# A change to a kernel

A Trainium2 kernel in raw Bass for eight cores. Each change is traced through the code before it is run; then its result is given, and at the end why.

## The inputs

From the reference program:

~~~python
D_MODEL = 2048
BATCH = 2
SEQ = 4096
DEPTH = 1
DEC_BATCH = 8
DEC_SEQ = 64
PAST_LEN = 4096
N_HEADS = 8
HEAD_DIM = 128
ATTN_W = N_HEADS * HEAD_DIM
CONV_CH = D_MODEL - ATTN_W
CONV_WIDTH = 3
IN_COLS = 3 * ATTN_W + 3 * CONV_CH
D_FF = ((8 * D_MODEL + 3 * 256 - 1) // (3 * 256)) * 256
QBLOCK = 128
EPS = 1e-6
def setup_inputs(seed: int = 0) -> dict:
    key = jax.random.key(seed)
    ks = jax.random.split(key, 20)
    f32 = jnp.float32
    nrm = lambda k, shape, s: jax.random.normal(k, shape, f32) * s
    return {
        "x_prompt": nrm(ks[0], (BATCH, SEQ, D_MODEL), 1.0),
        "x_sample": nrm(ks[1], (DEC_BATCH, DEC_SEQ, D_MODEL), 1.0),
        "cache_k": nrm(ks[2], (DEPTH, DEC_BATCH, PAST_LEN, N_HEADS, HEAD_DIM), 1.0),
        "cache_v": nrm(ks[3], (DEPTH, DEC_BATCH, PAST_LEN, N_HEADS, HEAD_DIM), 1.0),
        "state_conv": nrm(ks[4], (DEPTH, DEC_BATCH, CONV_WIDTH - 1, CONV_CH), 1.0),
        "g_norm1": 1.0 + nrm(ks[5], (DEPTH, D_MODEL), 0.01),
        "w_in": nrm(ks[6], (DEPTH, D_MODEL, IN_COLS), D_MODEL ** -0.5),
        "g_q": 1.0 + nrm(ks[7], (DEPTH, HEAD_DIM), 0.01),
        "g_k": 1.0 + nrm(ks[8], (DEPTH, HEAD_DIM), 0.01),
        "conv_w": nrm(ks[9], (DEPTH, CONV_WIDTH, CONV_CH), CONV_WIDTH ** -0.5),
        "g_attn_out": 1.0 + nrm(ks[10], (DEPTH, ATTN_W), 0.01),
        "g_conv_out": 1.0 + nrm(ks[11], (DEPTH, CONV_CH), 0.01),
        "w_out": nrm(ks[12], (DEPTH, D_MODEL, D_MODEL), D_MODEL ** -0.5),
        "g_norm2": 1.0 + nrm(ks[13], (DEPTH, D_MODEL), 0.01),
        "w_gate": nrm(ks[14], (DEPTH, D_MODEL, D_FF), D_MODEL ** -0.5),
        "w_up": nrm(ks[15], (DEPTH, D_MODEL, D_FF), D_MODEL ** -0.5),
        "w_down": nrm(ks[16], (DEPTH, D_FF, D_MODEL), D_FF ** -0.5),
    }
~~~

## The kernel

This version passes the check below. Parts that the changes do not touch are left out, as marked.

~~~python
import contextlib
import numpy as np
import ml_dtypes
import concourse.bass as bass
import concourse.mybir as mybir
from concourse.bass_utils import run_bass_kernel_spmd
F32 = mybir.dt.float32
BF = mybir.dt.bfloat16
AF = mybir.ActivationFunctionType
ALU = mybir.AluOpType
EPS = 1e-6
NEG = -30000.0
D = 2048
DFF = 5632
NOWN = 1088
NCV = 8 * 130 + 64
class Chain:
    def __init__(self, eng, sem):
        self.eng, self.sem, self.n = eng, sem, 0
    def step(self, ins):
        self.n += 1
        ins.then_inc(self.sem, 1)
    def settle(self):
        if self.n:
            self.eng.wait_ge(self.sem, self.n)
def build():
# ... lines 27 to 44 left out
    w_in_v = d["w_in"].rearrange("(kc p) n -> p kc n", p=128)
    with contextlib.ExitStack() as es:
        uid = [0]
        def sem(name, stack=None):
            uid[0] += 1
            return (stack or es).enter_context(nc.semaphore(f"{name}_{uid[0]}"))
        def sb(name, shape, dt, stack=None):
            uid[0] += 1
            return (stack or es).enter_context(nc.sbuf_tensor(f"{name}_{uid[0]}", list(shape), dt))
        def ps(name, shape, dt, stack):
            uid[0] += 1
            return stack.enter_context(nc.psum_tensor(f"{name}_{uid[0]}", list(shape), dt))
        identb = sb("identb", [128, 128], BF); negTb = sb("negTb", [128, 128], BF); negUb = sb("negUb", [128, 128], BF)
        maskpb = sb("maskpb", [128, 256], BF); masksb = sb("masksb", [128, 1024], BF); onesb = sb("onesbs", [128, 1], BF)
        gaT = sb("gaTs", [128, 8], F32); gcT = sb("gcTs", [128, 8], F32)
        cwT = sb("cwTs", [128, 24], F32); scT = sb("scTs", [128, 16], F32)
        gqs = sb("gqs", [128, 128], F32); gkb = sb("gkb", [128, 128], F32)
        ssq_a = sb("ssq_a", [128, 9], F32); ssq_c = sb("ssq_c", [128, 9], F32)
        ra = sb("ra", [128, 9], F32); rc = sb("rc", [128, 9], F32)
        lna = sb("lna", [128, 9], F32); lnc = sb("lnc", [128, 9], F32)
        def tr(pe, out, in_):
            return pe.transpose(out=out, in_=in_, identity=identb[:in_.shape[0], :in_.shape[0]])
        s_c = sem("c0")
# ... lines 68 to 70 left out
        with nc.Block() as blk:
            @blk.sync
            def _(sp):
                for nm, t in consts:
                    sp.dma_start(out=t[:], in_=d[nm][:, :]).then_inc(s_c, 16)
                sp.wait_ge(s_c, 16 * len(consts))
            @blk.vector
            def _(dve):
                dve.wait_ge(s_c, 16 * len(consts))
                dve.tensor_scalar(out=gqs[:], in0=gqs[:], scalar1=float(128.0 ** -0.5), scalar2=None, op0=ALU.mult)
        mblocks = [(m, 128) for m in range(8)] + [(8, 64)]
# ... lines 82 to 108 stand in the diff
        hnT = [sb(f"hnT{i}", [128, 16, 128], BF, es) for i in range(2)]
        hblk = [sb(f"hblk{i}", [128, 16, 130], BF, es) for i in range(2)]
        ss = [sb(f"ss{i}", [128, 1], F32, es) for i in range(2)]
# ... lines 112 to 120 left out
        kst = [sb(f"kTst{i}", [128, 8, 256], BF, es) for i in range(2)]
        vst = [sb(f"vst{i}", [128, 8, 2, 128], BF, es) for i in range(2)]
# ... lines 123 to 127 left out
        SMP = 32
# ... lines 129 to 141 left out
        s_x = [sem("xa"), sem("xb")]
# ... lines 143 to 148 left out
        use_of, release = {}, []
# ... lines 150 to 170 left out
        with nc.Block() as blk:
            @blk.sync
            def _(sp):
# ... lines 174 to 178 left out
                def store(bi):
# ... lines 180 to 191 left out
                    if bi < SMP and i2 == 1:
                        P = bi // 2
# ... lines 194 to 306 left out
            def _(dve):
# ... lines 308 to 323 left out
                def norm_half(bi, kind, o, dst, hf, r0, r1, g):
                    i2 = bi % 2
                    use = use_of[bi, kind]
                    for h in range(4):
                        c = hf * 512 + h * 128
                        ins = dve.scalar_tensor_tensor(out=dst[r0:r1, c:c + 128], in0=pKV[use % 4][r0:r1, h * 128:(h + 1) * 128],
# ... lines 330 to 362 left out
            def _(pe):
# ... lines 364 to 383 left out
                for bi in range(NB):
# ... lines 385 to 407 left out
                    if queries(bi):
                        pe.wait_ge(s_kn, kn_of[bi, "q1"])
                        if q_of[bi] >= 1:
                            pe.wait_ge(s_qT, q_of[bi])
# ... lines 412 to 438 stand in the diff
                top = 8 * s + 7
                for P in range(top, -1, -1):
                    c0 = max(0, P // 2 - 4 * s) * 128
                    units.append(dict(seq=len(seqs), first=P == top, last=P == 0, c0=c0, P=P, h=h, s=s,
                                      mask=P // 2 >= 4 * s and P % 2 == 1))
                seqs.append((h, s))
        first_smp = len(units)
        for P in range(16, -1, -1):
            units.append(dict(seq=len(seqs), first=P == 16, last=P == 0, c0=0, P=P, h=None, s=2, mask=False))
        seqs.append((None, 2))
        NU, NS = len(units), len(seqs)
# ... lines 450 to 461 stand in the diff
                for h in range(8):
                    b = h % 2
                    if h >= 2:
                        sp.wait_ge(s_O, last_of[2 * (h - 2) + 1] + 1)
                    for hf in range(2):
                        sp.dma_start(out=kTh[b][:, hf * 2048:(hf + 1) * 2048],
# ... lines 468 to 501 stand in the diff
                    else:
                        for hh in range(8):
                            ins = pool.tensor_scalar(out=mixA[:, hh, 1024:1088], in0=o32[b][:, hh * 64:(hh + 1) * 64],
                                                     scalar1=gaT[:, hh:hh + 1], scalar2=None, op0=ALU.mult)
                        ins.then_inc(s_mx, 1)
                    pool.wait_ge(s_sq, sq + 1)
# ... lines 508 to 534 stand in the diff
                    if ui >= 2:
                        pe.wait_ge(s_E, ui - 1)
# ... lines 537 to 572 left out
                def output(ui):
# ... lines 574 to 588 left out
                    else:
                        c = c_of(P)
                        pe.wait_ge(s_cv[c % 5], 16 * (c // 5 + 1))
                        for m in range(2):
                            for hh in range(8):
# ... lines 594 to 625 stand in the diff
                        act.wait_ge(s_S, it + 1)
                        if it >= 4:
                            act.wait_ge(s_w, it - 3)
                        act.activation(out=ef[it % 4][:, 0:3:2, c0:512],
                                       in_=pS[it % 2][:, :, c0:512], func=AF.Exp).then_inc(s_E, 1)
                    if 0 <= it - 2 < NU:
                        ui = it - 2
                        c0 = units[ui]['c0']
# ... lines 634 to 636 left out
                        act.activation(out=rr[ui % 2][:, c0:512], in_=pR[:, c0:512], func=AF.Exp).then_inc(s_R, 1)
                    if 0 <= it - 1 < NU:
                        ui = it - 1
# ... lines 640 to 854 stand in the diff
                pool.memset(ssq_c[64:128, 8:9], 1.0).then_inc(s_one, 1)
                for nn in range(4):
                    if nn >= 2:
                        pool.wait_ge(s_C, (nn - 1) * NM)
                    for half in range(2):
                        pool.dma_start(out=wo[nn % 2][:, half * 8:(half + 1) * 8, :],
                                       in_=w_out_v[:, half * 8:(half + 1) * 8, nn * 512:(nn + 1) * 512]).then_inc(s_wo[nn % 2], 16)
            @blk.scalar
            def _(act):
                ch = Chain(act, s_as)
                act.wait_ge(s_one, 2)
                for src, ln, dst in ((ssq_a, lna, ra), (ssq_c, lnc, rc)):
                    ch.step(act.activation(out=ln[:, :], in_=src[:, :], func=AF.Ln, scale=1.0 / 1024, bias=EPS))
                    ch.settle()
                    act.activation(out=dst[:, :], in_=ln[:, :], func=AF.Exp, scale=-0.5).then_inc(s_r, 1)
            @blk.tensor
            def _(pe):
                for c, (nn, m, R) in enumerate(work):
# ... lines 873 to 883 left out
                    for kc in range(8):
                        ins = pe.matmul(pC[b][:R, :], lhsT=mixC[:, kc, m * 128:m * 128 + R], rhs=wo[nn % 2][:, 8 + kc, :],
                                        start=kc == 0, stop=kc == 7)
                    ins.then_inc(s_C, 1)
            @blk.vector
            def _(dve):
                dve.wait_ge(s_r, 2)
# ... lines 891 to 896 stand in the diff
                    dve.wait_ge(s_fA, c + 1)
                    dve.wait_ge(s_C, c + 1)
                    dve.scalar_tensor_tensor(out=xs, in0=pC[b][:R, :], scalar=rc[:R, m:m + 1], in1=xs, op0=ALU.mult,
                                             op1=ALU.add).then_inc(s_fC, 1)
def stage_norm(nc, d, sb, ps, sem, tr, x1, mblocks, dstT):
    with contextlib.ExitStack() as es:
# ... lines 903 to 911 left out
        with nc.Block() as blk:
            @blk.sync
            def _(sp):
                sp.dma_start(out=gb[:], in_=d["g2bc"][:, :]).then_inc(s_g, 16)
            @blk.scalar
            def _(act):
                ch = Chain(act, s_as)
# ... lines 919 to 977 left out
        for G in range(NG + 1):
# ... lines 979 to 987 left out
                def load_w(G):
                    wi = G % 2
                    if G >= 2:
                        pool.wait_ge(s_up, (G - 1) * NGU)
                    pool.dma_start(out=wg[wi][:, :, :], in_=wgv[:, :, G * GW:(G + 1) * GW]).then_inc(s_wg[wi], 16)
                    pool.dma_start(out=wu[wi][:, :, :], in_=wuv[:, :, G * GW:(G + 1) * GW]).then_inc(s_wu[wi], 16)
# ... lines 994 to 1066 left out
            def _(sp):
                for m, R in mblocks:
                    sp.wait_ge(s_x, (NG - 1) * NDN + 4 * m + 4)
                    if m < 8:
                        sp.dma_start(out=d["y_p"][m * 128:(m + 1) * 128, :], in_=x1[:, m, :]).then_inc(s_y, 16)
                    else:
                        sp.dma_start(out=d["y_s"][:, :], in_=x1[:64, m, :]).then_inc(s_y, 16)
                sp.wait_ge(s_y, 16 * len(mblocks))
# ... lines 1075 to 1102 left out
        gaT=np.ascontiguousarray(f(g_attn_out)[0].reshape(8, 128).T),
        gcT=np.ascontiguousarray(f(g_conv_out)[0].reshape(8, 128).T),
        cwT=np.ascontiguousarray(f(conv_w)[0].reshape(3, 8, 128).transpose(2, 1, 0).reshape(128, 24)),
# ... lines 1106 to 1118 left out
    R = res.results
# ... lines 1120 to 1134 left out
~~~

## The check

Each version is built for the chip and then run in the instruction-level simulator with its race detector on. The run must end, and the outputs must be finite and agree with the reference within bounds. A version can fail by a data race, a semaphore race, a deadlock, NaN or inf, wrong values, a read of memory that it has not written, or a refusal by the build. The simulator fills memory that was never written with NaN and refuses most reads of bytes that still belong to an earlier tile. The race detector takes semaphore waits and drains, with what follows from them, as order. Queue order serves between TensorE's matmuls and transposes, except in the row-tile case below; on another engine it does not order a compute instruction's write after an earlier compute instruction's read, whatever the distance. It also counts as data races, when nothing orders them, two engines on one PSUM bank and 32-partition quadrant, reads included; two matmuls from different row tiles of one tiling mode into one bank and quadrant; and two Pool instructions in which different Q7 cores both read or both write the same 16 partitions, the cores being counted from each operand's start partition. A wait on an engine's compute instruction covers its earlier compute instructions. Most reads of SBUF or PSUM bytes last written under another tensor's name are refused, padding included.

## Change 1, to the kernel above

~~~diff
--- before.py
+++ after.py
@@ -82,27 +82,26 @@
         tiles = [(0, 512), (512, 512), (1024, 64)]
         with contextlib.ExitStack() as esM:
             mixA = sb("mixA", [128, 8, NOWN], BF, esM)
+            mixC = sb("mixC", [128, 8, NOWN], BF, esM)
             with contextlib.ExitStack() as esQ:
                 qT = sb("qTc", [128, 8, NOWN], BF, esQ)
                 knew = sb("knew", [128, 8, 128], BF, esQ)
                 vnew = sb("vnew", [128, 1024], BF, esQ)
-                stage_a(nc, d, sb, ps, sem, tr, w_in_v, mixA, qT, knew, vnew, gqs, gkb)
-                stage_attn(nc, d, sb, ps, sem, tr, qT, knew, vnew, identb, negTb, negUb, maskpb, masksb, onesb, gaT,
-                           mixA, ssq_a)
+                stage_a(nc, d, sb, ps, sem, tr, w_in_v, mixA, mixC, qT, knew, vnew, gqs, gkb)
+                stage_mix(nc, d, sb, ps, sem, tr, w_in_v, qT, knew, vnew, identb, negTb, negUb, maskpb, masksb, onesb, gaT,
+                          mixA, ssq_a, mixC, cwT, scT, gcT, ssq_c)
             with contextlib.ExitStack() as esC:
                 x1 = sb("x1", [128, 9, D], F32, esC)
-                with contextlib.ExitStack() as esC12:
-                    mixC = sb("mixC", [128, 8, NOWN], BF, esC12)
-                    stage_conv(nc, d, sb, ps, sem, w_in_v, mixC, x1, cwT, scT, gcT, onesb, ssq_c)
-                    stage_out(nc, d, sb, ps, sem, mblocks, mixA, mixC, x1, ssq_a, ssq_c, lna, lnc, ra, rc)
+                stage_out(nc, d, sb, ps, sem, mblocks, mixA, mixC, x1, ssq_a, ssq_c, lna, lnc, ra, rc)
                 h2T = sb("h2T", [128, 16, NOWN], BF, esC)
                 stage_norm(nc, d, sb, ps, sem, tr, x1, mblocks, h2T)
                 stage_ffn(nc, d, sb, ps, sem, tiles, mblocks, h2T, x1)
     return nc
-def stage_a(nc, d, sb, ps, sem, tr, w_in_v, spare, qT, knew, vnew, gqs, gkb):
+def stage_a(nc, d, sb, ps, sem, tr, w_in_v, spare0, spare1, qT, knew, vnew, gqs, gkb):
     with contextlib.ExitStack() as es:
-        w = [sb(f"wA{i}", [128, 16, 512], BF, es) for i in range(5)]
-        w.append(spare[:, :, :].rearrange("p a b -> p (a b)")[:, 0:8192].rearrange("p (k n) -> p k n", n=512))
+        w = [sb(f"wA{i}", [128, 16, 512], BF, es) for i in range(4)]
+        for t in (spare0, spare1):
+            w.append(t[:, :, :].rearrange("p a b -> p (a b)")[:, 0:8192].rearrange("p (k n) -> p k n", n=512))
         g1b = sb("g1b", [128, D], F32, es)
         xb = [sb(f"xb{i}", [128, D], F32, es) for i in range(2)]
         hn = [sb(f"hn{i}", [128, D], BF, es) for i in range(2)]
@@ -412,27 +411,37 @@
                         for h in range(8):
                             ins = tr(pe, pQT[:, h, :R], qbf[:R, h * 128:(h + 1) * 128])
                         ins.then_inc(s_trq, 1)
-def stage_attn(nc, d, sb, ps, sem, tr, qT, knew, vnew, identb, negTb, negUb, maskpb, masksb, onesb, gaT, mixA, ssq_a):
+def stage_mix(nc, d, sb, ps, sem, tr, w_in_v, qT, knew, vnew, identb, negTb, negUb, maskpb, masksb, onesb, gaT,
+              mixA, ssq_a, mixC, cwT, scT, gcT, ssq_c):
     with contextlib.ExitStack() as es:
         kTh = [sb(f"kTh{i}", [128, 4096], BF, es) for i in range(2)]
         Vh = [sb(f"Vh{i}", [128, 16, 256], BF, es) for i in range(2)]
         kst = [sb(f"kstc{i}", [128, 2, 1024], BF, es) for i in range(2)]
-        vst = [sb(f"vstc{i}", [128, 2, 1024], BF, es) for i in range(5)]
-        kTs = [sb(f"kTs{i}", [128, 16, 128], BF, es) for i in range(2)]
+        hTo = sb("hTo", [128, 16, NCV], BF, es)
+        flat = hTo[:, :, :].rearrange("p k t -> p (k t)")
+        vst = [flat[:, i * 2048:(i + 1) * 2048].rearrange("p (m n) -> p m n", m=2) for i in range(5)]
+        kTs = [flat[:, (5 + i) * 2048:(6 + i) * 2048].rearrange("p (a b) -> p a b", b=128) for i in range(2)]
+        wc = [sb(f"wc{i}", [128, 3, 16, 128], BF, es) for i in range(2)]
+        c32 = sb("c32", [128, 390], F32, es)
+        u32 = [sb(f"u32{i}", [128, 390], F32, es) for i in range(2)]
+        t1 = sb("t1", [128, 384], F32, es)
+        oc32 = [sb(f"oc32{i}", [128, 384], F32, es) for i in range(2)]
+        osqc = sb("osqc", [128, 384], F32, es)
+        cacc = sb("cacc", [128, 1152], F32, es)
+        cpT = sb("cpT", [128, 16], F32, es); csT = sb("csT", [128, 16], F32, es)
         ef = [sb(f"ef{i}", [128, 3, 512], BF, es) for i in range(4)]
         tt = [sb(f"tt{i}", [128, 512], BF, es) for i in range(2)]
         lg = [sb(f"lg{i}", [128, 512], BF, es) for i in range(2)]
         rr = [sb(f"rr{i}", [128, 512], BF, es) for i in range(2)]
         wt = [sb(f"wt{i}", [128, 2, 512], BF, es) for i in range(3)]
         o32 = [sb(f"o32{i}", [128, 512], F32, es) for i in range(2)]
-        osq = [sb(f"osq{i}", [128, 512], F32, es) for i in range(2)]
+        osq = sb("osq", [128, 512], F32, es)
         oacc = sb("oacc", [128, 1152], F32, es)
-        osum = sb("osum", [128, 512], F32, es)
-        oh = sb("oh", [128, 1152], BF, es); ol = sb("ol", [128, 1152], BF, es)
         pS = [ps(f"pS{i}", [128, 2, 512], F32, es) for i in range(2)]
         pR = ps("pR", [128, 512], F32, es)
         pO = ps("pO", [128, 512], F32, es)
-        pC = ps("pC", [128, 16, 128], BF, es)
+        pX = [ps(f"pX{i}", [128, 512], F32, es) for i in range(2)]
+        pC = [t[:, :].bitcast(BF).rearrange("p (a b) -> p a b", b=128) for t in pX]
         units, seqs = [], []
         for h in range(8):
             for s in range(2):
@@ -450,12 +459,35 @@
         last_of = {u['seq']: ui for ui, u in enumerate(units) if u['last']}
         def c_of(P):
             return 15 - P
+        tiles = [(0, 390), (390, 390), (780, 324)]
+        work = [(g, ti) for g in range(8) for ti in range(3)]
+        order = (1, 2, 0)
+        fill, n = [0] * (NU + 3), 0
+        for it in range(first_smp):
+            if units[it]['h'] >= 1:
+                fill[it] = {0: 8, 128: 7, 256: 6, 384: 4}[units[it]['c0']]
+            if it == first_smp - 1:
+                fill[it] = 1152 - n
+            n += fill[it]
+        done, n = [], 0
+        for it in range(first_smp):
+            n += fill[it]
+            while len(done) < n // 16:
+                done.append(it)
+        at_u = [done[3 * c + 1] + 1 for c in range(24)]
+        at_o = [max(at_u[c] + 3, done[3 * c + 2] + 1) for c in range(24)]
         s_kvl = [[sem("kva0"), sem("kva1")], [sem("kvb0"), sem("kvb1")]]
         s_ck = [sem("ck0"), sem("ck1")]; s_cv = [sem(f"cv{i}") for i in range(5)]
         s_C = sem("C"); s_kTs = [sem("kTsA"), sem("kTsD")]
         s_S = sem("S"); s_E = sem("E"); s_f = sem("f"); s_T = sem("T"); s_L = sem("L"); s_tri = sem("tri"); s_R = sem("R")
         s_w = sem("w"); s_O = sem("O"); s_oc = sem("oc"); s_mx = sem("mx"); s_sq = sem("sq"); s_sum = sem("sum")
         s_hi = sem("hi"); s_M = sem("M"); s_ps = sem("ps")
+        s_h = [sem(f"hl{i}") for i in range(3)]; s_wc = [sem("wc0"), sem("wc1")]; s_G = sem("G"); s_c = sem("c32")
+        s_u = sem("u"); s_co = sem("co"); s_csq = sem("csq"); s_csum = sem("csum"); s_cs = sem("cs")
+        s_out = sem("cvo"); s_ds = sem("dsc"); s_z = sem("zc")
+        release = []
+        for c in range(24):
+            release += [(s_c, c + 1), (s_u, c + 1), (s_co, c + 1)]
         with nc.Block() as blk:
             @blk.sync
             def _(sp):
@@ -468,34 +500,59 @@
                                      in_=d["k_keep"][h, :, hf * 2048:(hf + 1) * 2048]).then_inc(s_kvl[hf][b], 16)
                         sp.dma_start(out=Vh[b][:, hf * 8:(hf + 1) * 8, :],
                                      in_=d["v_keep"][h, :, hf * 8:(hf + 1) * 8, :]).then_inc(s_kvl[hf][b], 16)
+                    if h == 0:
+                        for ti, (T0, n) in enumerate(tiles):
+                            sp.dma_start(out=hTo[:, :, T0:T0 + n], in_=d["h_keep"][:, :, T0:T0 + n]).then_inc(s_h[ti], 16)
+                sp.wait_ge(s_cs, 16)
+                sp.dma_start(out=d["conv_pT"][:, :], in_=cpT[:, :]).then_inc(s_out, 16)
+                sp.dma_start(out=d["conv_sT"][:, :], in_=csT[:, :]).then_inc(s_out, 16)
+                sp.wait_ge(s_out, 32)
             @blk.gpsimd
             def _(pool):
                 ckv = d["ck"].rearrange("(P p m) n -> P p m n", p=128, m=2)
                 cvv = d["cv"].rearrange("(P p m) n -> P p m n", p=128, m=2)
-                def load_cache(P):
-                    c = c_of(P)
+                def load_keys(c):
                     if c >= 2:
                         pool.wait_ge(s_C, c - 1)
-                    pool.dma_start(out=kst[c % 2][:, :, :], in_=ckv[P]).then_inc(s_ck[c % 2], 16)
+                    pool.dma_start(out=kst[c % 2][:, :, :], in_=ckv[15 - c]).then_inc(s_ck[c % 2], 16)
+                def load_values(c):
                     if c >= 5:
                         pool.wait_ge(s_O, first_smp + c - 3)
-                    pool.dma_start(out=vst[c % 5][:, :, :], in_=cvv[P]).then_inc(s_cv[c % 5], 16)
-                load_cache(15)
-                load_cache(14)
-                load_cache(13)
-                pool.memset(oacc[:, 1088:1152], 0.0).then_inc(s_ps, 1)
-                for sq, (h, s) in enumerate(seqs):
+                    else:
+                        pool.wait_ge(s_G, 72)
+                    pool.dma_start(out=vst[c % 5][:, :, :], in_=cvv[15 - c]).then_inc(s_cv[c % 5], 16)
+                def load_w(g):
+                    if g >= 2:
+                        pool.wait_ge(s_G, 9 * (g - 1))
+                    for j in order:
+                        c0 = 3072 + 1024 * j + g * 128
+                        pool.dma_start(out=wc[g % 2][:, j, :, :], in_=w_in_v[:, :, c0:c0 + 128]).then_inc(s_wc[g % 2], 16)
+                def conv_out(c):
+                    g, ti = work[c]
+                    b = c % 2
+                    n = 384 if ti < 2 else 320
+                    pool.wait_ge(s_co, c + 1)
+                    if ti == 2:
+                        pool.tensor_copy(out=cpT[:, 2 * g:2 * g + 2], in_=u32[b][:, 258:260]).then_inc(s_cs, 1)
+                        pool.tensor_copy(out=csT[:, 2 * g:2 * g + 2], in_=u32[b][:, 324:326]).then_inc(s_cs, 1)
+                    if c >= 1:
+                        pool.wait_ge(s_csum, c)
+                    pool.tensor_scalar(out=mixC[:, g, ti * 384:ti * 384 + n], in0=oc32[b][:, :n], scalar1=gcT[:, g:g + 1], scalar2=None,
+                                       op0=ALU.mult)
+                    pool.tensor_tensor(out=osqc[:, :n], in0=oc32[b][:, :n], in1=oc32[b][:, :n], op=ALU.mult).then_inc(s_csq, 1)
+                    pool.wait_ge(s_csq, c + 1)
+                    acc = cacc[:, ti * 384:ti * 384 + n]
+                    if g == 0:
+                        pool.tensor_copy(out=acc, in_=osqc[:, :n]).then_inc(s_csum, 1)
+                    else:
+                        pool.tensor_tensor(out=acc, in0=acc, in1=osqc[:, :n], op=ALU.add).then_inc(s_csum, 1)
+                def attn_out(sq):
+                    h, s = seqs[sq]
                     b = sq % 2
-                    if sq == NS - 2:
-                        load_cache(12)
-                        load_cache(11)
-                    if sq == NS - 1:
-                        for P in range(10, -1, -1):
-                            load_cache(P)
                     pool.wait_ge(s_oc, sq + 1)
-                    if sq >= 2:
-                        pool.wait_ge(s_sum, sq - 1)
-                    pool.tensor_tensor(out=osq[b][:, :], in0=o32[b][:, :], in1=o32[b][:, :], op=ALU.mult).then_inc(s_sq, 1)
+                    if sq >= 1:
+                        pool.wait_ge(s_sum, sq)
+                    pool.tensor_tensor(out=osq[:, :], in0=o32[b][:, :], in1=o32[b][:, :], op=ALU.mult).then_inc(s_sq, 1)
                     if h is not None:
                         pool.tensor_scalar(out=mixA[:, h, s * 512:(s + 1) * 512], in0=o32[b][:, :], scalar1=gaT[:, h:h + 1],
                                            scalar2=None, op0=ALU.mult).then_inc(s_mx, 1)
@@ -508,27 +565,53 @@
                     if h is not None:
                         acc = oacc[:, s * 512:(s + 1) * 512]
                         if h == 0:
-                            pool.tensor_copy(out=acc, in_=osq[b][:, :]).then_inc(s_sum, 1)
+                            pool.tensor_copy(out=acc, in_=osq[:, :]).then_inc(s_sum, 1)
                         else:
-                            pool.wait_ge(s_sum, sq - 1)
-                            pool.tensor_tensor(out=acc, in0=acc, in1=osq[b][:, :], op=ALU.add).then_inc(s_sum, 1)
-                    else:
-                        pool.tensor_tensor(out=osum[:, 0:256], in0=osq[b][:, 0:256], in1=osq[b][:, 256:512], op=ALU.add).then_inc(s_ps, 1)
+                            pool.tensor_tensor(out=acc, in0=acc, in1=osq[:, :], op=ALU.add).then_inc(s_sum, 1)
+                    else:
+                        pool.tensor_tensor(out=osq[:, 0:256], in0=osq[:, 0:256], in1=osq[:, 256:512], op=ALU.add).then_inc(s_ps, 1)
                         pool.wait_ge(s_ps, 2)
-                        pool.tensor_tensor(out=osum[:, 256:384], in0=osum[:, 0:128], in1=osum[:, 128:256], op=ALU.add).then_inc(s_ps, 1)
+                        pool.tensor_tensor(out=osq[:, 0:128], in0=osq[:, 0:128], in1=osq[:, 128:256], op=ALU.add).then_inc(s_ps, 1)
                         pool.wait_ge(s_ps, 3)
-                        pool.tensor_tensor(out=oacc[:, 1024:1088], in0=osum[:, 256:320], in1=osum[:, 320:384], op=ALU.add).then_inc(s_sum, 1)
+                        pool.tensor_tensor(out=oacc[:, 1024:1088], in0=osq[:, 0:64], in1=osq[:, 64:128], op=ALU.add).then_inc(s_sum, 1)
+                load_w(0)
+                load_w(1)
+                pool.memset(oacc[:, 1088:1152], 0.0).then_inc(s_ps, 1)
+                pool.memset(cacc[:, 1088:1152], 0.0).then_inc(s_z, 1)
+                for it in range(NU + 3):
+                    for c in range(24):
+                        if at_o[c] + 1 == it:
+                            conv_out(c)
+                    for g in range(2, 8):
+                        if done[9 * (g - 1) - 1] + 1 == it:
+                            load_w(g)
+                    if it == first_smp - 24:
+                        load_keys(0)
+                        load_keys(1)
+                    if it == first_smp:
+                        for c in range(5):
+                            load_values(c)
+                    if first_smp < it <= first_smp + 16:
+                        c = it - first_smp - 1
+                        if 2 <= c + 2 < 16:
+                            load_keys(c + 2)
+                        if 5 <= c < 16:
+                            load_values(c)
+                    if it >= 3 and units[it - 3]['last']:
+                        attn_out(units[it - 3]['seq'])
             @blk.tensor
             def _(pe):
                 def cache_keys(P):
                     c = c_of(P)
                     pe.wait_ge(s_ck[c % 2], 16 * (c // 2 + 1))
+                    if c == 0:
+                        pe.wait_ge(s_co, 24)
                     if c >= 1:
                         pe.wait_ge(s_kTs[0], c)
                         pe.wait_ge(s_kTs[1], c)
                     for h in range(8):
                         for m in range(2):
-                            ins = tr(pe, pC[:, 2 * h + m, :], kst[c % 2][:, m, h * 128:(h + 1) * 128])
+                            ins = tr(pe, pC[h // 4][:, 2 * (h % 4) + m, :], kst[c % 2][:, m, h * 128:(h + 1) * 128])
                     ins.then_inc(s_C, 1)
                 def scores(ui):
                     u = units[ui]; b = ui % 2; c0 = u['c0']; h = u['h']; P = u['P']
@@ -594,32 +677,54 @@
                                 ins = pe.matmul(pO[:, hh * 64:(hh + 1) * 64], lhsT=vst[c % 5][:, m, hh * 128:(hh + 1) * 128],
                                                 rhs=w[:, m, hh * 64:(hh + 1) * 64], start=False, stop=u['last'] and m == 1 and hh == 7)
                     ins.then_inc(s_O, 1)
-                cache_keys(15)
+                n_cv = [0]
+                def conv(count):
+                    for _ in range(count):
+                        k, kc = divmod(n_cv[0], 16)
+                        n_cv[0] += 1
+                        c, k3 = divmod(k, 3)
+                        g, ti = work[c]
+                        T0, n = tiles[ti]
+                        if kc == 0:
+                            if ti == 0 and k3 == 0:
+                                pe.wait_ge(s_wc[g % 2], 48 * (g // 2 + 1))
+                            if g == 0 and k3 == 0:
+                                pe.wait_ge(s_h[ti], 16)
+                            if k >= 2:
+                                pe.wait_ge(*release[k - 2])
+                        ins = pe.matmul(pX[k % 2][:, :n], lhsT=wc[g % 2][:, order[k3], kc, :], rhs=hTo[:, kc, T0:T0 + n],
+                                        start=kc == 0, stop=kc == 15)
+                        if kc == 15:
+                            ins.then_inc(s_G, 1)
                 scores(0)
                 for it in range(NU + 3):
                     if it + 1 < NU:
                         scores(it + 1)
-                        if it + 1 >= first_smp and 0 <= units[it + 1]['P'] - 1 < 15:
-                            cache_keys(units[it + 1]['P'] - 1)
-                    if 0 <= it - 3 < NU:
+                    if it - 3 >= 0:
                         output(it - 3)
+                    conv(fill[it] // 2)
+                    if it + 1 < NU and it + 1 >= first_smp and units[it + 1]['P'] >= 1:
+                        cache_keys(units[it + 1]['P'] - 1)
                     if 0 <= it - 2 < NU:
                         rest(it - 2)
+                    conv(fill[it] - fill[it] // 2)
                     if 0 <= it - 1 < NU:
                         triangle(it - 1)
-                pe.wait_ge(s_hi, 2)
-                for m in range(9):
-                    pe.matmul(pO[:, m:m + 1], lhsT=oh[:, m * 128:(m + 1) * 128], rhs=onesb[:, :], start=m == 0, stop=False)
-                    ins = pe.matmul(pO[:, m:m + 1], lhsT=ol[:, m * 128:(m + 1) * 128], rhs=onesb[:, :], start=False, stop=m == 8)
-                ins.then_inc(s_M, 1)
+                pe.wait_ge(s_hi, 4)
+                for acc, hi, lo in ((pO, ef[0], ef[1]), (pR, ef[2], ef[3])):
+                    hi = hi[:, :, :].rearrange("p a b -> p (a b)")
+                    lo = lo[:, :, :].rearrange("p a b -> p (a b)")
+                    for m in range(9):
+                        pe.matmul(acc[:, m:m + 1], lhsT=hi[:, m * 128:(m + 1) * 128], rhs=onesb[:, :], start=m == 0, stop=False)
+                        ins = pe.matmul(acc[:, m:m + 1], lhsT=lo[:, m * 128:(m + 1) * 128], rhs=onesb[:, :], start=False, stop=m == 8)
+                    ins.then_inc(s_M, 1)
             @blk.scalar
             def _(act):
                 def move_cache(c):
                     act.wait_ge(s_C, c + 1)
                     if c >= 2:
                         act.wait_ge(s_S, first_smp + c)
-                    act.activation(out=kTs[c % 2][:, 0:8, :], in_=pC[:, 0:8, :], func=AF.Copy).then_inc(s_kTs[0], 1)
-                move_cache(0)
+                    act.activation(out=kTs[c % 2][:, 0:8, :], in_=pC[0][:, :, :], func=AF.Copy).then_inc(s_kTs[0], 1)
                 for it in range(NU + 2):
                     if it < NU:
                         u = units[it]; c0 = u['c0']
@@ -640,215 +745,134 @@
                         c0 = units[ui]['c0']
                         act.wait_ge(s_T, ui + 1)
                         act.activation(out=lg[ui % 2][:, c0:512], in_=tt[ui % 2][:, c0:512], func=AF.Ln, bias=1.0).then_inc(s_L, 1)
-                    if it + 1 < NU and it + 1 >= first_smp and 0 <= units[it + 1]['P'] - 1 < 15:
+                    for c in range(24):
+                        if done[3 * c] == it:
+                            n = tiles[work[c][1]][1]
+                            act.wait_ge(s_G, 3 * c + 1)
+                            if c >= 1:
+                                act.wait_ge(s_u, c)
+                            act.activation(out=c32[:, :n], in_=pX[(3 * c) % 2][:, :n], func=AF.Copy).then_inc(s_c, 1)
+                    if it + 1 < NU and it + 1 >= first_smp and units[it + 1]['P'] >= 1:
                         move_cache(c_of(units[it + 1]['P'] - 1))
             @blk.vector
             def _(dve):
+                ch = Chain(dve, s_ds)
                 def move_cache(c):
                     dve.wait_ge(s_C, c + 1)
                     if c >= 2:
                         dve.wait_ge(s_S, first_smp + c)
-                    dve.tensor_copy(out=kTs[c % 2][:, 8:16, :], in_=pC[:, 8:16, :]).then_inc(s_kTs[1], 1)
-                move_cache(0)
+                    dve.tensor_copy(out=kTs[c % 2][:, 8:16, :], in_=pC[1][:, :, :]).then_inc(s_kTs[1], 1)
+                def blocks_of(c):
+                    u = u32[c % 2]
+                    if work[c][1] < 2:
+                        return [(u[:, 0:390].rearrange("p (b t) -> p b t", t=130), t1[:, 0:384].rearrange("p (b t) -> p b t", t=128), 128)]
+                    return [(u[:, 0:260].rearrange("p (b t) -> p b t", t=130), t1[:, 0:256].rearrange("p (b t) -> p b t", t=128), 128),
+                            (u[:, 260:326].rearrange("p (b t) -> p b t", t=66), t1[:, 256:320].rearrange("p (b t) -> p b t", t=64), 64)]
+                def conv_u(c):
+                    g, ti = work[c]
+                    u, ph = u32[c % 2], pX[(3 * c + 1) % 2]
+                    dve.wait_ge(s_c, c + 1)
+                    dve.wait_ge(s_G, 3 * c + 2)
+                    if c >= 3:
+                        dve.wait_ge(s_cs, 2 * (c // 3))
+                    if ti < 2:
+                        dve.tensor_tensor(out=u[:, :390], in0=ph[:, :390], in1=c32[:, :390], op=ALU.mult).then_inc(s_u, 1)
+                    else:
+                        dve.tensor_tensor(out=u[:, 0:260], in0=ph[:, 0:260], in1=c32[:, 0:260], op=ALU.mult)
+                        dve.tensor_copy(out=u[:, 260:262], in_=scT[:, 2 * g:2 * g + 2])
+                        dve.tensor_tensor(out=u[:, 262:326], in0=ph[:, 260:324], in1=c32[:, 260:324], op=ALU.mult).then_inc(s_u, 1)
+                def conv_tap(c, tap):
+                    g, ti = work[c]
+                    w = cwT[:, 3 * g + tap:3 * g + tap + 1]
+                    if tap == 2:
+                        dve.wait_ge(s_u, c + 1)
+                    ch.settle()
+                    for U, T, n in blocks_of(c):
+                        if tap == 2:
+                            ch.step(dve.tensor_scalar(out=T, in0=U[:, :, 2:2 + n], scalar1=w, scalar2=None, op0=ALU.mult))
+                        else:
+                            ch.step(dve.scalar_tensor_tensor(out=T, in0=U[:, :, tap:tap + n], scalar=w, in1=T, op0=ALU.mult, op1=ALU.add))
+                def conv_gate(c):
+                    g, ti = work[c]
+                    o, pb = oc32[c % 2], pX[(3 * c + 2) % 2]
+                    T = blocks_of(c)[0][1]
+                    dve.wait_ge(s_G, 3 * c + 3)
+                    if c >= 2:
+                        dve.wait_ge(s_csq, c - 1)
+                    ch.settle()
+                    if ti < 2:
+                        dve.tensor_tensor(out=o[:, 0:384].rearrange("p (b t) -> p b t", t=128),
+                                          in0=pb[:, 0:390].rearrange("p (b t) -> p b t", t=130)[:, :, 2:130], in1=T,
+                                          op=ALU.mult).then_inc(s_co, 1)
+                    else:
+                        dve.tensor_tensor(out=o[:, 0:256].rearrange("p (b t) -> p b t", t=128),
+                                          in0=pb[:, 0:260].rearrange("p (b t) -> p b t", t=130)[:, :, 2:130], in1=T, op=ALU.mult)
+                        dve.tensor_tensor(out=o[:, 256:320], in0=pb[:, 260:324], in1=t1[:, 256:320], op=ALU.mult).then_inc(s_co, 1)
                 for it in range(NU + 3):
-                    if 0 <= it - 1 < NU:
-                        ui = it - 1
-                        c0 = units[ui]['c0']
-                        e = ef[ui % 4]
-                        dve.wait_ge(s_E, ui + 1)
+                    if it < NU:
+                        c0 = units[it]['c0']
+                        e = ef[it % 4]
+                        dve.wait_ge(s_E, it + 1)
                         dve.scalar_tensor_tensor(out=e[:, 1, c0:512], in0=e[:, 0, c0:512], scalar=1.0, in1=e[:, 2, c0:512],
                                                  op0=ALU.add, op1=ALU.mult).then_inc(s_f, 1)
-                        dve.wait_ge(s_f, ui + 1)
-                        if ui >= 2:
-                            dve.wait_ge(s_L, ui - 1)
-                        dve.tensor_tensor(out=tt[ui % 2][:, c0:512], in0=e[:, 0, c0:512], in1=e[:, 1, c0:512], op=ALU.add).then_inc(s_T, 1)
-                    if it + 1 < NU and it + 1 >= first_smp and 0 <= units[it + 1]['P'] - 1 < 15:
-                        move_cache(c_of(units[it + 1]['P'] - 1))
+                        dve.wait_ge(s_f, it + 1)
+                        if it >= 2:
+                            dve.wait_ge(s_L, it - 1)
+                        dve.tensor_tensor(out=tt[it % 2][:, c0:512], in0=e[:, 0, c0:512], in1=e[:, 1, c0:512], op=ALU.add).then_inc(s_T, 1)
                     if 0 <= it - 2 < NU:
                         ui = it - 2
-                        u = units[ui]
-                        c0 = u['c0']
+                        c0 = units[ui]['c0']
                         n = 512 - c0
                         dve.wait_ge(s_R, ui + 1)
                         if ui >= 3:
                             dve.wait_ge(s_O, ui - 2)
                         dve.tensor_tensor(out=wt[ui % 3][:, :, c0:512], in0=ef[ui % 4][:, 0:2, c0:512],
                                           in1=rr[ui % 2][:, c0:512].unsqueeze(1).to_broadcast([128, 2, n]), op=ALU.mult).then_inc(s_w, 1)
-                    if 0 <= it - 3 < NU and units[it - 3]['last']:
+                    if it >= 3 and units[it - 3]['last']:
                         sq = units[it - 3]['seq']
                         dve.wait_ge(s_O, it - 2)
                         if sq >= 2:
                             dve.wait_ge(s_mx, sq - 1)
                         dve.tensor_copy(out=o32[sq % 2][:, :], in_=pO[:, :]).then_inc(s_oc, 1)
+                    for c in range(24):
+                        if it == at_u[c]:
+                            conv_u(c)
+                        if at_u[c] < it <= at_u[c] + 3:
+                            conv_tap(c, 2 - (it - at_u[c] - 1))
+                        if it == at_o[c]:
+                            conv_gate(c)
+                    if it + 1 < NU and it + 1 >= first_smp and units[it + 1]['P'] >= 1:
+                        move_cache(c_of(units[it + 1]['P'] - 1))
                 dve.wait_ge(s_sum, NS)
+                dve.wait_ge(s_csum, 24)
                 dve.wait_ge(s_ps, 1)
-                dve.tensor_copy(out=oh[:, :], in_=oacc[:, :]).then_inc(s_hi, 1)
-                dve.wait_ge(s_hi, 1)
-                dve.tensor_tensor(out=ol[:, :], in0=oacc[:, :], in1=oh[:, :], op=ALU.subtract).then_inc(s_hi, 1)
-                dve.wait_ge(s_M, 1)
+                dve.wait_ge(s_z, 1)
+                for i, (acc, hi, lo) in enumerate(((oacc, ef[0], ef[1]), (cacc, ef[2], ef[3]))):
+                    hi = hi[:, :, :].rearrange("p a b -> p (a b)")
+                    lo = lo[:, :, :].rearrange("p a b -> p (a b)")
+                    dve.tensor_copy(out=hi[:, 0:1152], in_=acc[:, :]).then_inc(s_hi, 1)
+                    dve.wait_ge(s_hi, 2 * i + 1)
+                    dve.tensor_tensor(out=lo[:, 0:1152], in0=acc[:, :], in1=hi[:, 0:1152], op=ALU.subtract).then_inc(s_hi, 1)
+                dve.wait_ge(s_M, 2)
                 dve.tensor_copy(out=ssq_a[:, :], in_=pO[:, 0:9])
-def stage_conv(nc, d, sb, ps, sem, w_in_v, mixC, x1, cwT, scT, gcT, onesb, ssq_c):
-    with contextlib.ExitStack() as es:
-        NP = 6
-        hTo = sb("hTo", [128, 16, NCV], BF, es)
-        wc = [sb(f"wc{i}", [128, 3, 16, 128], BF, es) for i in range(2)]
-        c32 = [sb(f"c32{i}", [128, 390], F32, es) for i in range(2)]
-        u32 = [sb(f"u32{i}", [128, 390], F32, es) for i in range(2)]
-        t1 = [sb(f"t1{i}", [128, 384], F32, es) for i in range(2)]
-        oc32 = [sb(f"oc32{i}", [128, 384], F32, es) for i in range(2)]
-        osq = [sb(f"osqc{i}", [128, 384], F32, es) for i in range(2)]
-        cacc = sb("cacc", [128, 1152], F32, es)
-        ch_ = sb("chi", [128, 1152], BF, es); cl_ = sb("clo", [128, 1152], BF, es)
-        cpT = sb("cpT", [128, 16], F32, es); csT = sb("csT", [128, 16], F32, es)
-        pG = [ps(f"pG{i}", [128, 512], F32, es) for i in range(NP)]
-        pQ = ps("pQ", [128, 16], F32, es)
-        s_h = [sem(f"hl{i}") for i in range(3)]; s_x = sem("xl")
-        s_wc = [sem("wc0"), sem("wc1")]; s_G = sem("G"); s_c = sem("c32"); s_u = sem("u"); s_us = sem("us"); s_oc = sem("oc")
-        s_sq = sem("sq"); s_sum = sem("sum"); s_cs = sem("cs"); s_out = sem("cvo"); s_ds = sem("dsc")
-        s_hi = sem("hic"); s_Q = sem("Q"); s_z = sem("zc")
-        tiles = [(0, 390), (390, 390), (780, 324)]
-        work = [(g, ti) for g in range(8) for ti in range(3)]
-        order = (1, 2, 0)
-        release = []
-        for c in range(24):
-            release += [(s_c, c + 1), (s_u, c + 1), (s_oc, c + 1)]
-        with nc.Block() as blk:
-            @blk.sync
-            def _(sp):
-                for ti, (T0, n) in enumerate(tiles):
-                    sp.dma_start(out=hTo[:, :, T0:T0 + n], in_=d["h_keep"][:, :, T0:T0 + n]).then_inc(s_h[ti], 16)
-                for m in range(8):
-                    sp.dma_start(out=x1[:, m, :], in_=d["x_own"][m * 128:(m + 1) * 128, :]).then_inc(s_x, 16)
-                sp.dma_start(out=x1[:64, 8, :], in_=d["x_smp"][:, :]).then_inc(s_x, 16)
-                sp.wait_ge(s_x, 16 * 9)
-                sp.wait_ge(s_cs, 16)
-                sp.dma_start(out=d["conv_pT"][:, :], in_=cpT[:, :]).then_inc(s_out, 16)
-                sp.dma_start(out=d["conv_sT"][:, :], in_=csT[:, :]).then_inc(s_out, 16)
-                sp.wait_ge(s_out, 32)
-            @blk.tensor
-            def _(pe):
-                for c, (g, ti) in enumerate(work):
-                    T0, n = tiles[ti]
-                    for k3, j in enumerate(order):
-                        k = 3 * c + k3
-                        if ti == 0 and k3 == 0:
-                            pe.wait_ge(s_wc[g % 2], 48 * (g // 2 + 1))
-                        if g == 0 and k3 == 0:
-                            pe.wait_ge(s_h[ti], 16)
-                        if k >= NP:
-                            pe.wait_ge(*release[k - NP])
-                        for kc in range(16):
-                            ins = pe.matmul(pG[k % NP][:, :n], lhsT=wc[g % 2][:, j, kc, :], rhs=hTo[:, kc, T0:T0 + n],
-                                            start=kc == 0, stop=kc == 15)
-                        ins.then_inc(s_G, 1)
-                pe.wait_ge(s_hi, 2)
-                for m in range(9):
-                    pe.matmul(pQ[:, m:m + 1], lhsT=ch_[:, m * 128:(m + 1) * 128], rhs=onesb[:, :], start=m == 0, stop=False)
-                    ins = pe.matmul(pQ[:, m:m + 1], lhsT=cl_[:, m * 128:(m + 1) * 128], rhs=onesb[:, :], start=False, stop=m == 8)
-                ins.then_inc(s_Q, 1)
-            @blk.scalar
-            def _(act):
-                for c, (g, ti) in enumerate(work):
-                    T0, n = tiles[ti]
-                    act.wait_ge(s_G, 3 * c + 1)
-                    if c >= 2:
-                        act.wait_ge(s_u, c - 1)
-                    act.activation(out=c32[c % 2][:, :n], in_=pG[(3 * c) % NP][:, :n], func=AF.Copy).then_inc(s_c, 1)
-            @blk.vector
-            def _(dve):
-                ch = Chain(dve, s_ds)
-                n_cs = 0
-                for c, (g, ti) in enumerate(work):
-                    T0, n = tiles[ti]
-                    b = c % 2
-                    u, t, o, cc = u32[b], t1[b], oc32[b], c32[b]
-                    ph, pb = pG[(3 * c + 1) % NP], pG[(3 * c + 2) % NP]
-                    dve.wait_ge(s_c, c + 1)
-                    dve.wait_ge(s_G, 3 * c + 2)
-                    if n_cs:
-                        dve.wait_ge(s_cs, n_cs)
-                    if ti < 2:
-                        dve.tensor_tensor(out=u[:, :390], in0=ph[:, :390], in1=cc[:, :390], op=ALU.mult).then_inc(s_u, 1)
-                        parts = [(u[:, 0:390].rearrange("p (b t) -> p b t", t=130), t[:, 0:384].rearrange("p (b t) -> p b t", t=128), 128)]
-                    else:
-                        dve.tensor_tensor(out=u[:, 0:260], in0=ph[:, 0:260], in1=cc[:, 0:260], op=ALU.mult)
-                        dve.tensor_copy(out=u[:, 260:262], in_=scT[:, 2 * g:2 * g + 2]).then_inc(s_us, 1)
-                        dve.tensor_tensor(out=u[:, 262:326], in0=ph[:, 260:324], in1=cc[:, 260:324], op=ALU.mult).then_inc(s_u, 1)
-                        parts = [(u[:, 0:260].rearrange("p (b t) -> p b t", t=130), t[:, 0:256].rearrange("p (b t) -> p b t", t=128), 128),
-                                 (u[:, 260:326].rearrange("p (b t) -> p b t", t=66), t[:, 256:320].rearrange("p (b t) -> p b t", t=64), 64)]
-                        n_cs += 2
-                    dve.wait_ge(s_u, c + 1)
-                    for U, T, w in parts:
-                        ch.step(dve.tensor_scalar(out=T, in0=U[:, :, 2:2 + w], scalar1=cwT[:, 3 * g + 2:3 * g + 3], scalar2=None,
-                                                  op0=ALU.mult))
-                    ch.settle()
-                    for tap in (1, 0):
-                        for U, T, w in parts:
-                            ch.step(dve.scalar_tensor_tensor(out=T, in0=U[:, :, tap:tap + w], scalar=cwT[:, 3 * g + tap:3 * g + tap + 1],
-                                                             in1=T, op0=ALU.mult, op1=ALU.add))
-                        ch.settle()
-                    dve.wait_ge(s_G, 3 * c + 3)
-                    if c >= 2:
-                        dve.wait_ge(s_sq, c - 1)
-                    if ti < 2:
-                        dve.tensor_tensor(out=o[:, 0:384].rearrange("p (b t) -> p b t", t=128),
-                                          in0=pb[:, 0:390].rearrange("p (b t) -> p b t", t=130)[:, :, 2:130], in1=parts[0][1],
-                                          op=ALU.mult).then_inc(s_oc, 1)
-                    else:
-                        dve.tensor_tensor(out=o[:, 0:256].rearrange("p (b t) -> p b t", t=128),
-                                          in0=pb[:, 0:260].rearrange("p (b t) -> p b t", t=130)[:, :, 2:130], in1=parts[0][1],
-                                          op=ALU.mult)
-                        dve.tensor_tensor(out=o[:, 256:320], in0=pb[:, 260:324], in1=t[:, 256:320], op=ALU.mult).then_inc(s_oc, 1)
-                dve.wait_ge(s_sum, 24)
-                dve.wait_ge(s_z, 1)
-                dve.tensor_copy(out=ch_[:, :], in_=cacc[:, :]).then_inc(s_hi, 1)
-                dve.wait_ge(s_hi, 1)
-                dve.tensor_tensor(out=cl_[:, :], in0=cacc[:, :], in1=ch_[:, :], op=ALU.subtract).then_inc(s_hi, 1)
-                dve.wait_ge(s_Q, 1)
-                dve.tensor_copy(out=ssq_c[:, :], in_=pQ[:, 0:9])
-            @blk.gpsimd
-            def _(pool):
-                def load_w(g):
-                    if g >= 2:
-                        pool.wait_ge(s_G, 9 * (g - 1))
-                    for j in order:
-                        c0 = 3072 + 1024 * j + g * 128
-                        pool.dma_start(out=wc[g % 2][:, j, :, :], in_=w_in_v[:, :, c0:c0 + 128]).then_inc(s_wc[g % 2], 16)
-                load_w(0)
-                load_w(1)
-                pool.memset(cacc[:, 1088:1152], 0.0).then_inc(s_z, 1)
-                for c, (g, ti) in enumerate(work):
-                    b = c % 2
-                    if ti == 0 and 1 <= g < 7:
-                        load_w(g + 1)
-                    n = 384 if ti < 2 else 320
-                    pool.wait_ge(s_oc, c + 1)
-                    if ti == 2:
-                        pool.tensor_copy(out=cpT[:, 2 * g:2 * g + 2], in_=u32[b][:, 258:260]).then_inc(s_cs, 1)
-                        pool.tensor_copy(out=csT[:, 2 * g:2 * g + 2], in_=u32[b][:, 324:326]).then_inc(s_cs, 1)
-                    if c >= 2:
-                        pool.wait_ge(s_sum, c - 1)
-                    pool.tensor_scalar(out=mixC[:, g, ti * 384:ti * 384 + n], in0=oc32[b][:, :n], scalar1=gcT[:, g:g + 1], scalar2=None,
-                                       op0=ALU.mult)
-                    pool.tensor_tensor(out=osq[b][:, :n], in0=oc32[b][:, :n], in1=oc32[b][:, :n], op=ALU.mult).then_inc(s_sq, 1)
-                    pool.wait_ge(s_sq, c + 1)
-                    acc = cacc[:, ti * 384:ti * 384 + n]
-                    if g == 0:
-                        pool.tensor_copy(out=acc, in_=osq[b][:, :n]).then_inc(s_sum, 1)
-                    else:
-                        pool.wait_ge(s_sum, c - 2)
-                        pool.tensor_tensor(out=acc, in0=acc, in1=osq[b][:, :n], op=ALU.add).then_inc(s_sum, 1)
+                dve.tensor_copy(out=ssq_c[:, :], in_=pR[:, 0:9])
 def stage_out(nc, d, sb, ps, sem, mblocks, mixA, mixC, x1, ssq_a, ssq_c, lna, lnc, ra, rc):
     with contextlib.ExitStack() as es:
         wo = [sb(f"wo{i}", [128, 16, 512], BF, es) for i in range(2)]
         pA = [ps(f"pA{i}", [128, 512], F32, es) for i in range(2)]
         pC = [ps(f"pC{i}", [128, 512], F32, es) for i in range(2)]
         w_out_v = d["w_out"].rearrange("(kc p) n -> p kc n", p=128)
+        s_x = [sem(f"xl{i}") for i in range(9)]
         s_one = sem("one"); s_wo = [sem("wo0"), sem("wo1")]; s_as = sem("aso"); s_r = sem("r"); s_A = sem("A"); s_C = sem("C")
         s_fA = sem("fA"); s_fC = sem("fC")
         NM = len(mblocks)
         work = [(nn, m, R) for nn in range(4) for m, R in mblocks]
         with nc.Block() as blk:
+            @blk.sync
+            def _(sp):
+                for m, R in mblocks:
+                    src = d["x_own"][m * 128:(m + 1) * 128, :] if m < 8 else d["x_smp"][:, :]
+                    sp.dma_start(out=x1[:R, m, :], in_=src).then_inc(s_x[m], 16)
             @blk.gpsimd
             def _(pool):
                 pool.memset(ssq_a[64:128, 8:9], 1.0).then_inc(s_one, 1)
@@ -891,6 +915,8 @@
                 for c, (nn, m, R) in enumerate(work):
                     b = c % 2
                     xs = x1[:R, m, nn * 512:(nn + 1) * 512]
+                    if nn == 0:
+                        dve.wait_ge(s_x[m], 16)
                     dve.wait_ge(s_A, c + 1)
                     dve.scalar_tensor_tensor(out=xs, in0=pA[b][:R, :], scalar=ra[:R, m:m + 1], in1=xs, op0=ALU.mult,
                                              op1=ALU.add).then_inc(s_fA, 1)
~~~

### Trace

1. Hunks in order.
- Top level: `mixC` moves out beside `mixA`; `stage_conv` merges into `stage_mix`; `x1` is no longer live with it.
- `stage_a`: four own `w` slots plus views of `mixA` and `mixC`.
- `stage_mix` buffers: `hTo` hosts `vst` and `kTs` views; `wc`, `u32`, `oc32`, `cacc` and others are added; `osq` becomes single; `oh`, `ol`, `osum` go; `pX[0..1]` serve conv and, bitcast, `pC`.
- Schedule: `fill`, `done`, `at_u`, `at_o`, new semaphores, `release`.
- SP: `hTo` loads, conv state stores.
- Pool: `load_keys`, `load_values`, `load_w`, `conv_out`, `attn_out` by iteration.
- PE: `cache_keys` gains `pe.wait_ge(s_co, 24)`; `conv(count)` is interleaved; the final sums use `ef`.
- ACT, DVE: conv evacuation per iteration, `move_cache` at the tail of iterations.
- `stage_out`: loads `x1` itself with `s_x[m]`.

2. SBUF, in bytes per partition.
Constants: 768+512+2048+2+64+96+64+1024+216 = 4794. `mixA`+`mixC` = 34816. `qT`, `knew`, `vnew` = 21504.
Stage: `kTh` 16384, `Vh` 16384, `kst` 8192, `hTo` 35328, `wc` 24576, `c32` 1560, `u32` 3120, `t1` 1536, `oc32` 3072, `osqc` 1536, `cacc` 4608, `cpT`/`csT` 128, `ef` 12288, `tt`/`lg`/`rr` 6144, `wt` 6144, `o32` 4096, `osq` 2048, `oacc` 4608, total 151752.
The whole is 212866, against 224−16 = 208 KiB = 212992, the Trainium skill's approximate SBUF budget. It fits by 126 bytes before any padding. Rounding small tensors such as the 2-byte `onesb` could exceed it, and the allocator's rounding is not printed. The raw total fits; some risk of a refusal remains.

3. PSUM: `pS` takes 2×2 banks, `pR` one, `pO` one, `pX` two: eight. Each `pC` view is 8×128 bf16 = 2 KiB, one bank. ACT reads `pC[0]` and DVE reads `pC[1]`, so those two reads stand in different banks.

4. Do the views inside `hTo` overwrite live data? `vst` ends at element 10240 and `kTs` at 14336, of 17664. `load_values(0..4)` does `pool.wait_ge(s_G, 72)`, after all 72 conv groups. `kTs` is written after `s_C`, which PE raises behind its conv matmuls if those were issued earlier. That order on PE needs checking against the schedule.

5. Run the schedule. For s=0, P runs 7..0: `c0` = 384, 384, 256, 256, 128, 128, 0, 0, so fill is 2·(4+6+7+8) = 50. For s=1, P runs 15..0: 2·(4+6+7)+10·8 = 114. One head is 24 units and 164 matmuls; `first_smp` = 192; h=0 has no fill. Seven heads would give 1148; before it=191 the count is 1140, so `fill[191]` = 1152−1140 = 12. Then `done` has 72 entries, with `done[70]` = 190 (1140 ≥ 1136, 1132 at it=189) and `done[71]` = 191.
For c=23: `at_u` = 191, `at_o` = max(194, 192) = 194.

6. Middle trips: can PE's conv block on DVE too early? Group 3c+3 waits `release[3c+1]`, that is `s_u` c+1, from `conv_u(c)` in DVE iteration D+1 with D = `done[3c+1]`. With at most 8 matmuls an iteration, after D at most 7 of group 3c+2 are done, so 15 after D+1; group 3c+3 starts no earlier than D+2. DVE iteration D+1 needs `s_R` for unit D-1, whose `triangle(D-1)` is issued in PE iteration D. That precedes, so the middle runs.
First trips: group 0 waits `s_wc[0]` ≥ 48, which `load_w(0)` supplies with three DMAs of 16, and `s_h[0]` ≥ 16 from SP. Satisfied.

7. The last conv trip, PE at it=191. `scores(192)` and `output(188)` come first, then `conv(fill[it] // 2)` = `conv(6)`, bringing the count to 1146: group 71 has 10 of its 16 matmuls. Next comes
`if it + 1 < NU and it + 1 >= first_smp and units[it + 1]['P'] >= 1: cache_keys(units[it + 1]['P'] - 1)`.
Here it+1 = 192, and the sample sequence begins at P=16 (`for P in range(16, -1, -1)`), so `cache_keys(15)` is called, with c = 0. `load_keys(0)` at it=168 satisfies `s_ck[0]` ≥ 16. Then `if c == 0: pe.wait_ge(s_co, 24)`.

8. Who raises `s_co` to 24? Only `conv_gate`, once per c, on DVE. The 24th is `conv_gate(23)`, which waits `dve.wait_ge(s_G, 3 * c + 3)` = 72. The 72nd `s_G` increment rides on kc==15 of group 71, the last matmul of `conv(fill[it] - fill[it] // 2)` at it=191, which stands after `cache_keys` and `rest(189)` on the same PE stream. PE waits for DVE; DVE waits for PE's later instruction. Could another increment reach 24? c runs 0..23 with one `then_inc(s_co, 1)` in either branch, so no.

9. A second loop confirms it. `conv_gate(23)` stands in DVE iteration 194. At the end of DVE iteration 191, `move_cache(0)` waits `s_C` ≥ 1, which only `cache_keys(15)` raises after its `s_co` wait. Even without the unfinished matmuls, DVE could not reach iteration 194.

10. Remaining places. `ef` reuse at the end follows `s_sum` ≥ 17 and all units. `x1` rows are waited by `s_x[m]` ≥ 16 at nn==0, one semaphore per DMA. `u32` overwrites from c ≥ 3 wait `s_cs` ≥ 2·(c//3), covering both state copies.

11. The wait in step 7 is reached on every schedule, at PE iteration 191, and is never met: a certain hang. The narrow SBUF margin is the only rival that could come earlier, and the raw sum fits. The forecast is a deadlock.

Verdict before the run: it deadlocks (chance of passing: 3 in 100).

### Result

The version was refused by the build.

~~~text
AssertionError: ran out of SBUF while allocating tensor oacc_134 (dt.float32[128, 1152]); need 4608B, have 4352B (base=224992, top=229344)
  line 1120, in kernel: _NC_CACHE['nc'] = build()
  line 91, in build: stage_mix(nc, d, sb, ps, sem, tr, w_in_v, qT, knew, vnew, identb, negTb, negUb, maskpb, masksb, onesb, gaT,
  line 439, in stage_mix: oacc = sb("oacc", [128, 1152], F32, es)
  line 53, in sb: return (stack or es).enter_context(nc.sbuf_tensor(f"{name}_{uid[0]}", list(shape), dt))
~~~

## Trying a fix

The build stops at `oacc`: 4608 bytes are needed and 4352 are left from base 224992 to top 229344, so 256 are missing. Step 2's 208258 raw bytes before `oacc`, with 16384 reserved, end 350 below that base, likely padding; top is 32 below 224 KiB. Hence 126 − 32 − 350 = −256. The merge of both stages' buffers caused it. At least 256 bytes must go. `osqc` and `osq` serve only Pool, in turn, so one buffer saves 1536, given waits on `s_csum` and `s_sum` between the two uses. Steps 7 to 9 also hold: `cache_keys(15)` needs `conv_gate(23)` by vector iteration 191. Starting the fill at iteration 20 adds 32 matmuls, so the last groups end earlier.

~~~diff
--- before.py
+++ after.py
@@ -427,5 +427,4 @@
         t1 = sb("t1", [128, 384], F32, es)
         oc32 = [sb(f"oc32{i}", [128, 384], F32, es) for i in range(2)]
-        osqc = sb("osqc", [128, 384], F32, es)
         cacc = sb("cacc", [128, 1152], F32, es)
         cpT = sb("cpT", [128, 16], F32, es); csT = sb("csT", [128, 16], F32, es)
@@ -437,4 +436,6 @@
         o32 = [sb(f"o32{i}", [128, 512], F32, es) for i in range(2)]
         osq = sb("osq", [128, 512], F32, es)
+        osqc = osq
+        ran = [0, 0]
         oacc = sb("oacc", [128, 1152], F32, es)
         pS = [ps(f"pS{i}", [128, 2, 512], F32, es) for i in range(2)]
@@ -465,8 +466,6 @@
         fill, n = [0] * (NU + 3), 0
         for it in range(first_smp):
-            if units[it]['h'] >= 1:
-                fill[it] = {0: 8, 128: 7, 256: 6, 384: 4}[units[it]['c0']]
-            if it == first_smp - 1:
-                fill[it] = 1152 - n
+            if it >= 20:
+                fill[it] = min(1152 - n, {0: 8, 128: 7, 256: 6, 384: 4}[units[it]['c0']])
             n += fill[it]
         done, n = [], 0
@@ -538,4 +537,7 @@
                     if c >= 1:
                         pool.wait_ge(s_csum, c)
+                    if ran[1]:
+                        pool.wait_ge(s_sum, ran[1])
+                    ran[0] = c + 1
                     pool.tensor_scalar(out=mixC[:, g, ti * 384:ti * 384 + n], in0=oc32[b][:, :n], scalar1=gcT[:, g:g + 1], scalar2=None,
                                        op0=ALU.mult)
@@ -553,4 +555,7 @@
                     if sq >= 1:
                         pool.wait_ge(s_sum, sq)
+                    if ran[0]:
+                        pool.wait_ge(s_csum, ran[0])
+                    ran[1] = sq + 1
                     pool.tensor_tensor(out=osq[:, :], in0=o32[b][:, :], in1=o32[b][:, :], op=ALU.mult).then_inc(s_sq, 1)
                     if h is not None:
~~~

Sharing frees 1536 bytes for a shortage of 256, and each added wait counts only increments of earlier Pool instructions. The new fill gives `done[70]` = 186 and `done[71]` = 188, so `at_u[23]` = 187 and `at_o[23]` = 190, before `move_cache(0)` in iteration 191. Middle trips keep their phases, since 32 is two whole groups. The main risk is that `mixC` now stays allocated through `stage_norm` and `stage_ffn`, whose left-out buffers may not fit. Chance of passing: 72 in 100.

The patched version passed the check.

The run confirms that the patched version builds, finishes and agrees with the reference; it was not run on a chip. `stage_norm` and `stage_ffn` fit beside `mixC`. The patch cures the fault for the check and gives up the separate `osqc`: convolution and attention squares now take turns. The earlier fill was not tested alone. "Steps 7 to 9 also hold" goes too far: step 9's last sentence rests on left-out lines.

## Why change 1 failed

The printed shapes are not the whole cost of a stage: the allocator needs room for each whole tensor between its base and its top, whatever was lost to rounding before it. Before the change, `stage_attn` and `stage_conv` opened separate stacks, so the buffers of one were freed before the other allocated its own. The merge made most of both sets live at once, beside `qT`, `knew`, `vnew` and both mix tensors; it dropped `oh`, `ol` and `osum` and made `vst` and `kTs` views of `hTo`, which was not enough.

On a chip. The build refuses this version, so no program exists and nothing reaches a chip.

The trace in hindsight. Step 2 went wrong in its weighing. Its sum, 212866, recounts correctly, but it took the approximate 208 KiB as an exact limit and left the rounding unsettled: "It fits by 126 bytes before any padding". Step 11 then ranked the refusal below the hang because "the raw sum fits".

The message's top, less the scratch, leaves 212960, so even the unrounded margin was 94 bytes. Rounding `onesb`, the six tensors of 36 bytes and the three of 1560 to 32 bytes, an inferred granule, would add 222, more than either margin. The other 128 bytes above the printed shapes are not accounted for by printed lines. A refusal also comes before any iteration can run.

Steps 7 and 8 and the `move_cache(0)` loop of step 9 hold on recount, though no run showed the hang: `done[71]` is 191, and `cache_keys(15)` waits for `s_co` 24 with six matmuls of group 71 still behind it. The last sentence of step 9, like step 6 where it ties `s_R` to `rest`, is not borne out by printed lines, since those that show what the `s_R` increment waits for are left out. In the patched version `if it >= 20:` puts the last convolution matmul in iteration 188 and `conv_gate(23)` in 190, before `move_cache(0)` in 191, which removes that loop.

To carry over. When a change makes more buffers live together and the byte total comes within a few hundred bytes of an approximate SBUF limit, add up the rounding of every odd-sized tensor before ranking any run-time fault above a refusal by the build.
